# A change to a kernel

A Trainium2 kernel in Tile. Each change is traced through the code before it is run; then its result is given, and at the end why.

## The inputs

From the reference program:

~~~python
D_MODEL = 1024
BATCH = 1
SEQ = 1024
DEPTH = 1
DEC_BATCH = 1
DEC_SEQ = 64
PAST_LEN = 1024
CHUNK = 64
N_PREV_CHUNKS = 8
BAND_PAST = N_PREV_CHUNKS * CHUNK
BAND = BAND_PAST + CHUNK
HEAD_DIM = 64
H_A = 8
H_B = 8
WIDTH_A = H_A * HEAD_DIM
WIDTH_B = H_B * HEAD_DIM
MIX_WIDTH = WIDTH_A + WIDTH_B
IN_COLS = 3 * WIDTH_A + 3 * WIDTH_B + H_B
REL_CLIP = 128
Q_BLOCK = 128
N_MEM = 256
H_M = 4
HEAD_DIM_M = D_MODEL // H_M
D_FF = 2816
CONV_W = 3
EPS = 1e-6
kernel_name = "hybrid_chunk_band_fox_stream_step"
_drawn_inputs = setup_inputs
def setup_inputs(seed: int = 0) -> dict:
    key = jax.random.key(seed)
    ks = jax.random.split(key, 32)
    f32 = jnp.float32
    L = DEPTH
    la = min(BAND_PAST, PAST_LEN)
    def nrm(k, shape, scale=1.0):
        return jax.random.normal(k, shape, f32) * scale
    def gain(k, shape):
        return 1.0 + 0.1 * nrm(k, shape)
    return {
        'x_prompt': nrm(ks[0], (BATCH, SEQ, D_MODEL)),
        'x_sample': nrm(ks[1], (DEC_BATCH, DEC_SEQ, D_MODEL)),
        'cache_a_k': nrm(ks[2], (L, DEC_BATCH, la, H_A, HEAD_DIM)),
        'cache_a_v': nrm(ks[3], (L, DEC_BATCH, la, H_A, HEAD_DIM)),
        'cache_b_k': nrm(ks[4], (L, DEC_BATCH, PAST_LEN, H_B, HEAD_DIM)),
        'cache_b_v': nrm(ks[5], (L, DEC_BATCH, PAST_LEN, H_B, HEAD_DIM)),
        'cache_b_logf': jax.nn.log_sigmoid(3.0 + nrm(ks[6], (L, DEC_BATCH, PAST_LEN, H_B))),
        'cache_mem_k': nrm(ks[7], (L, DEC_BATCH, N_MEM, H_M, HEAD_DIM_M)),
        'cache_mem_v': nrm(ks[8], (L, DEC_BATCH, N_MEM, H_M, HEAD_DIM_M)),
        'state_conv': nrm(ks[9], (L, DEC_BATCH, CONV_W - 1, D_FF)),
        'mem_prompt': nrm(ks[10], (BATCH, N_MEM, D_MODEL)),
        'w_in': nrm(ks[11], (L, D_MODEL, IN_COLS), D_MODEL ** -0.5),
        'b_f': 3.0 + 0.1 * nrm(ks[12], (L, H_B)),
        'g_qa': gain(ks[13], (L, HEAD_DIM)),
        'g_ka': gain(ks[14], (L, HEAD_DIM)),
        'rel_bias': nrm(ks[15], (L, H_A, 2 * REL_CLIP + 1), 0.1),
        'g_qb': gain(ks[16], (L, HEAD_DIM)),
        'g_kb': gain(ks[17], (L, HEAD_DIM)),
        'w_o': nrm(ks[18], (L, MIX_WIDTH, D_MODEL), MIX_WIDTH ** -0.5),
        'g_norm1': gain(ks[19], (L, D_MODEL)),
        'g_norm2': gain(ks[20], (L, D_MODEL)),
        'g_mem': gain(ks[21], (L, D_MODEL)),
        'w_mq': nrm(ks[22], (L, D_MODEL, D_MODEL), D_MODEL ** -0.5),
        'w_mkv': nrm(ks[23], (L, D_MODEL, 2 * D_MODEL), D_MODEL ** -0.5),
        'g_mq': gain(ks[24], (L, HEAD_DIM_M)),
        'g_mk': gain(ks[25], (L, HEAD_DIM_M)),
        'w_mo': nrm(ks[26], (L, D_MODEL, D_MODEL), D_MODEL ** -0.5),
        'g_norm3': gain(ks[27], (L, D_MODEL)),
        'w_up': nrm(ks[28], (L, D_MODEL, 2 * D_FF), D_MODEL ** -0.5),
        'w_conv': nrm(ks[29], (L, CONV_W, D_FF), CONV_W ** -0.5),
        'b_conv': nrm(ks[30], (L, D_FF), 0.02),
        'w_down': nrm(ks[31], (L, D_FF, D_MODEL), D_FF ** -0.5),
    }
def setup_inputs(seed=0):
    import zlib
    import numpy as np
    out = dict(_drawn_inputs(seed))
    spreads = {}
    factors = {'cache_b_logf': 2.864,
     'g_qa': 7.228,
     'rel_bias': 8.0,
     'g_norm2': 4.99,
     'g_mq': 4.36,
     'b_conv': 5.477}
    for name, (base, spread) in spreads.items():
        noise = np.random.default_rng([zlib.crc32(name.encode()), seed]).standard_normal(out[name].shape)
        drawn = base * np.exp(spread * noise) if base else spread * noise
        out[name] = __import__('jax').numpy.asarray(drawn.astype(out[name].dtype))
    for name, factor in factors.items():
        out[name] = (out[name] * factor).astype(out[name].dtype)
    return out
~~~

## The kernel

This version passes the check below. Parts that the changes do not touch are left out, as marked.

~~~python
from contextlib import ExitStack
import concourse.bass as bass
import concourse.tile as tile
from concourse import mybir
from concourse._compat import with_exitstack
F32 = mybir.dt.float32
F32R = mybir.dt.float32r
ACT = mybir.ActivationFunctionType
ALU = mybir.AluOpType
AX = mybir.AxisListType
PSUM = bass.MemoryType.PSUM
DRAM = bass.MemoryType.DRAM
P = 128
T = 1024
S = 64
N = T + S
D = 1024
KT = 8
NT = T // P
# ... lines 20 to 27 left out
EPS = 1e-6
# ... lines 29 to 32 left out
H, Q = N // 2, N // 4
ROWS = (0, 4, 1, 5, 2, 6, 3, 7)
NG = NF // 2
@with_exitstack
def hybrid_step(ctx: ExitStack, tc: tile.TileContext, i: dict, o: dict):
    nc = tc.nc
    act, dve, pool, pe = nc.scalar, nc.vector, nc.gpsimd, nc.tensor
    def f32(ap):
        return ap.bitcast(F32)
    act.preload_act_table_set("natural_log_exp_and_others")
    const = ctx.enter_context(tc.tile_pool(name="const", bufs=1, side="left"))
    dram = ctx.enter_context(tc.tile_pool(name="dram", bufs=1, space=DRAM))
    ident = const.tile([P, P], F32, name="ident")
    pool.memset(ident, 0.0)
    pool.affine_select(out=ident, in_=ident, compare_op=ALU.not_equal, fill=1.0, base=0,
                       pattern=[[-1, P]], channel_multiplier=1)
    gcol = const.tile([P, 4, KT], F32, name="gcol")
    mhalf = const.tile([P, 4], F32, name="mhalf")
    dve.memset(mhalf, -0.5)
    gk = const.tile([P, 2, 64], F32, name="gk")
    gd = const.tile([P, 2, 2], F32, name="gd")
    bfb = const.tile([P, 8], F32, name="bfb")
# ... lines 55 to 61 stand in the diff
        y = pl.tile([rows, n], F32, name="rsq_y", bufs=3)
        a = pl.tile([rows, n], F32, name="rsq_a", bufs=3)
        act.activation(y, ms, ACT.Ln)
        act.activation(y, y, ACT.Exp, scale=-0.5)
        dve.tensor_tensor(a, ms, y, op=ALU.mult)
        dve.scalar_tensor_tensor(a, a, -0.5, y, op0=ALU.mult, op1=ALU.mult)
        dve.scalar_tensor_tensor(out, a, 1.5, y, op0=ALU.add, op1=ALU.mult)
# ... lines 69 to 81 stand in the diff
    wk = right.enter_context(tc.tile_pool(name="wk", bufs=1, side="right"))
    heads = ExitStack()
    wa = heads.enter_context(tc.tile_pool(name="wa", bufs=1, side="right"))
    def bank(tag):
        return ps.tile([P, 512], F32, name=tag, bufs=1 if tag in ("tq", "O") else 2)
    left = ExitStack()
    xp = left.enter_context(tc.tile_pool(name="xp", bufs=1, side="left"))
    wp = left.enter_context(tc.tile_pool(name="wp", bufs=1, side="left"))
    x2 = [xp.tile([P, KT, T], F32R, name=f"x{n}") for n in ("hi", "lo")]
    xs = xp.tile([P, KT, 2, S], F32R, name="xs")
    def load_w(p, k):
        nw = 392 if p == 0 else 384
        raw = wp.tile([P, 392], F32, name="wraw", bufs=4)
        nc.sync.dma_start(raw[:, :nw], i["w0"][k] if p == 0 else i["w1"][p - 1, k])
        return raw
    def split_w(p, k, raw):
        nw = 392 if p == 0 else 384
        hi = wp.tile([P, 392], F32R, name="whi", bufs=12)
        lo = wp.tile([P, 392], F32R, name="wlo", bufs=12)
        act.copy(hi[:, :nw], raw[:, :nw])
        e = dve if k % 2 and (p == 0 or k > 3) else pool
        e.tensor_tensor(lo[:, :nw], raw[:, :nw], f32(hi[:, :nw]), op=ALU.subtract)
        return hi, lo
    def split_x(hi, lo, raw, k, first):
        if k % 2 and first:
            pool.tensor_scalar(hi, raw, gcol[:, 0, k:k + 1], 1.0, op0=ALU.mult, op1=ALU.mult)
        else:
            act.activation(hi, raw, ACT.Copy, scale=gcol[:, 0, k:k + 1])
        dve.scalar_tensor_tensor(lo, raw, gcol[:, 0, k:k + 1], f32(hi), op0=ALU.mult, op1=ALU.subtract)
    def mem_stats():
        for t in range(2):
            xn = wk.tile([P, N], F32, name="s", bufs=4)
            nc.sync.dma_start(xn[:, :D], i["mem"][t * P:(t + 1) * P])
            act.activation(xn[:, :D], xn[:, :D], ACT.Square, scale=1.0 / 32, accum_out=msum[:, t:t + 1])
# ... lines 116 to 138 stand in the diff
            raw = f32(wk.tile([P, 4, 2, P], F32R, name=("pth", "ptl")[z], bufs=2)).rearrange("p k a t -> p k (a t)")
        else:
            raw = wk.tile([P, N], F32, name="s", bufs=4)[:, :4 * n].rearrange("p (k t) -> p k t", k=4)
        nc.sync.dma_start(raw, i["xT"][4 * z:4 * z + 4, :, c * 256:c * 256 + n].rearrange("k p t -> p k t"))
        return raw
    def split_col(c, k, raw):
        dst = [xs[:, k, a] for a in range(2)] if c == 4 else [a[:, k, c * 256:(c + 1) * 256] for a in x2]
# ... lines 146 to 155 stand in the diff
    wraws, xraws = [load_w(0, 0)], [wk.tile([P, N], F32, name="s", bufs=4)[:, :1024].rearrange("p (k t) -> p k t", k=4) for _ in range(2)]
    def load_x0(a, b):
        nc.sync.dma_start(xraws[a // 4][:, a % 4:a % 4 + b - a], i["xT"][a:b, :, 0:256].rearrange("k p t -> p k t"))
    load_x0(0, 2)
    nc.sync.dma_start(gcol, i["gcol"].rearrange("n p k -> p n k"))
    wraws.append(load_w(0, 1))
    load_x0(2, 4)
    wraws += [load_w(0, k) for k in (2, 3)]
    load_x0(4, 8)
    for k in (4, 6):
# ... lines 166 to 186 stand in the diff
        def __init__(self):
            self.kh = wa.tile([P, 2, 256], F32R, name="kh", bufs=5)
            self.kl = wa.tile([P, 2, 256], F32R, name="kl", bufs=5)
            self.v = wa.tile([P, 2, 2, 2, 64], F32R, name="v", bufs=5)
            self.q = wa.tile([P, 2, 256], F32R, name="q", bufs=2)
    groups = {}
    def squares(src, rows):
        sq = wk.tile([P, 256], F32, name="sq", bufs=2)
        act.activation(sq[:rows], src, ACT.Square, scale=0.125)
        return sq
    def qk_norm(p, sq, raw, eps_ap, rows):
        kind = p // 4
        m = wa.tile([P, 4], F32, name="m", bufs=3)
        r = wa.tile([P, 4], F32, name="r", bufs=3)
        dve.tensor_reduce(m[:rows], sq[:rows].rearrange("p (h d) -> p h d", h=4), axis=AX.X, op=ALU.add)
        qk = wa.tile([P, 4, 2, 64], F32, name="qk", bufs=2)
        if kind == 0:
            pool.tensor_scalar(m[:rows], m[:rows], eps_ap, 1.0, op0=ALU.add, op1=ALU.mult)
            pool.tensor_tensor(r[:rows], m[:rows], mhalf[:rows, 0:4], op=ALU.pow)
            pool.tensor_tensor(qk[:rows], raw[:rows, :256].rearrange("p (h o d) -> p h o d", h=4, o=1).broadcast_to([rows, 4, 2, 64]),
                               r[:rows].rearrange("p (h o d) -> p h o d", o=1, d=1).broadcast_to([rows, 4, 2, 64]), op=ALU.mult)
        else:
            dve.tensor_scalar(m[:rows], m[:rows], eps_ap, None, op0=ALU.add)
            pool.tensor_tensor(r[:rows], m[:rows], mhalf[:rows, 0:4], op=ALU.pow)
            for h in range(4):
                pool.tensor_scalar(qk[:rows, h],
                                   raw[:rows, h * 64:(h + 1) * 64].rearrange("p (o d) -> p o d", o=1).broadcast_to([rows, 2, 64]),
                                   r[:rows, h:h + 1], 1.0, op0=ALU.mult, op1=ALU.mult)
        ko = wa.tile([P, 2, 64], F32, name="ko", bufs=2)
        pool.tensor_tensor(ko[:rows], qk[:rows, 2:4].rearrange("p h a d -> p (h a d)")[:, 64:192].rearrange("p (h d) -> p h d", h=2),
                           gk[:rows, kind:kind + 1].broadcast_to([rows, 2, 64]), op=ALU.mult)
        return qk, ko.rearrange("p h d -> p (h d)")
    def gained(*items, at_once=False):
        for n, (hi, lo, src, g, rows) in enumerate(items):
            if n == 0 or not at_once:
                for h, _, s, e, _ in items if at_once else items[n:n + 1]:
                    act.activation(h, s, ACT.Copy, scale=e)
            dve.scalar_tensor_tensor(lo, src[rows], g[rows], f32(hi[rows]), op0=ALU.mult, op1=ALU.subtract)
# ... lines 225 to 242 left out
    def products(p, t):
        nw = 392 if p == 0 else 384
        pj = bank("pj")
# ... lines 246 to 249 left out
    def proj(p, t, pj):
# ... lines 251 to 253 left out
        raw = wa.tile([P, 256], F32, name="qkraw", bufs=2)
        act.copy(raw, pj[:, 0:256])
        sq = squares(pj[:, 0:256], P)
        vf = wa.tile([P, 2, 64], F32, name="vf", bufs=2)
        act.activation(vf.rearrange("p h d -> p (h d)"), pj[:, 256:384], ACT.Copy, scale=rstd1[:, t:t + 1])
        if p == 0:
            dve.scalar_tensor_tensor(flog[:, t], pj[:, 384:392], rstd1[:, t:t + 1], bfb, op0=ALU.mult, op1=ALU.add)
        qk = kflat = None
        def norm():
            nonlocal qk, kflat
            qk, kflat = qk_norm(p, sq, raw, eps1[:, t:t + 1], P)
            dve.tensor_copy(g.v[:, j, :, 0], vf)
            dve.tensor_tensor(g.v[:, j, :, 1], vf, f32(g.v[:, j, :, 0]), op=ALU.subtract)
        def turn():
            tq = bank("tq").rearrange("p (a b) -> p a b", a=4)
# ... lines 269 to 283 left out
    def proj_sample(p, subs):
        nw = 392 if p == 0 else 384
        pj = bank("pj")
# ... lines 287 to 292 left out
        sq = squares(sm[:, 0:256], S)
        vf = wa.tile([P, 2, 64], F32, name="vf", bufs=2)
        act.activation(vf[:S].rearrange("p h d -> p (h d)"), sm[:, 256:384], ACT.Copy, scale=rstd1[:S, 8:9])
        if p == 0:
            dve.scalar_tensor_tensor(flog[:S, 8], sm[:, 384:392], rstd1[:S, 8:9], bfb[:S], op0=ALU.mult, op1=ALU.add)
        qk = ko = None
        def norm():
            nonlocal qk, ko
            qk, ko = qk_norm(p, sq, sm, eps1[:S, 8:9], S)
# ... lines 302 to 310 left out
    def forget():
# ... lines 312 to 318 left out
        def logs():
            act.activation(z, fl, ACT.Abs)
            act.activation(z, z, ACT.Exp, scale=-1.0)
# ... lines 322 to 325 left out
            dve.tensor_tensor(c, c, u, op=ALU.mult)
            dve.tensor_tensor(z, z, c, op=ALU.subtract)
            dve.scalar_tensor_tensor(lf.rearrange("p t h -> p (t h)"), fl, 0.0, z, op0=ALU.min, op1=ALU.subtract)
            nc.sync.dma_start(o["logf"][0:T].rearrange("(t p) h -> p t h", p=P), lf[:, 0:NT])
            nc.sync.dma_start(o["logf"][T:N], lf[:S, NT])
        def turned(c0):
            nonlocal lt
            if c0 == 0:
                lt = wk.tile([P, N], F32, name="s", bufs=4)
            tp = bank("tq").rearrange("p (a b) -> p a b", a=4)
# ... lines 336 to 340 left out
            else:
                dve.tensor_copy(ls, tp[:8, 0, :S])
        def scan(n):
            nonlocal lt, cs
            cs = wk.tile([P, N], F32, name="s", bufs=4)
            if n == N:
                lt = wk.tile([P, N], F32, name="s", bufs=4)
                nc.sync.dma_start(lt[:8, 0:T], i["clogf"])
                dve.tensor_copy(lt[:8, T:N], ls)
            dve.tensor_tensor_scan(cs[:8, :n], lt[:8, :n], lt[:8, :n], 0.0, op0=ALU.add, op1=ALU.bypass)
            dve.tensor_scalar(lt[:8, :n], cs[:8, :n], -1.0, None, op0=ALU.mult)
            nc.sync.dma_start(negc if n == T else negs, lt[:8, :n])
        def back(n):
            tp = bank("tq").rearrange("p (a b) -> p a b", a=4)
            tf = tp.rearrange("p a b -> p (a b)")
            if n == T:
                for t in range(NT):
                    pe.transpose(tf[:, t * 8:t * 8 + 8], cs[:8, t * P:(t + 1) * P], ident[:8, :8])
                dve.tensor_copy(ctok.rearrange("p t h -> p (t h)"), tf[:, 0:64])
            else:
                pe.transpose(tf[:S, 0:8], cs[:8, T:N], ident[:8, :8])
                ev = tf[:S, 0:8].rearrange("p (q two) -> p q two", two=2)
# ... lines 363 to 370 stand in the diff
            if p < 4:
                t = wa.tile([P, T], F32, name="bias", bufs=2)[:, :640]
# ... lines 373 to 380 stand in the diff
                nc.sync.dma_start(t, negc[head:head + 1].broadcast_to([P, T]))
            bias[p, h] = t
    mixes = {}
    class Attn:
        def __init__(self, p, g, h):
            self.p, self.g, self.h = p, g, h
            self.lo = max(0, 2 * g - 4) if p < 4 else 0
        def window(self, j):
            t = 2 * self.g + j
            return (max(0, t - 4) if self.p < 4 else 0), t
        def scores(self):
            self.s = {}
            return [lambda: self.score(0), lambda: self.score(1)]
        def score(self, j):
            p, g, h = self.p, self.g, self.h
            w0, t = self.window(j)
            n = (t - w0 + 1) * P
            s = wk.tile([P, N], F32, name="s", bufs=4)
            self.s[j] = s
            if p >= 4:
                head = 2 * (p - 4) + h
                pool.tensor_scalar(s[:, :n], bias[p, h][:, :n], ctok[:, t, head:head + 1], 1.0, op0=ALU.add, op1=ALU.mult)
# ... lines 403 to 407 left out
            sp = ps.tile([P, 2, 512], F32, name="S", bufs=1).rearrange("p a b -> p (a b)")
# ... lines 409 to 416 left out
            mx = wk.tile([P, 1], F32, name="mx", bufs=4)
            sm = wk.tile([P, 1], F32, name="ssum", bufs=4)
            dve.tensor_tensor_reduce(out=s[:, :n], in0=sp[:, off:off + n], in1=b, scale=-1.0, scalar=BIG,
                                     op0=ALU.add, op1=ALU.min, accum_out=mx)
            act.activation(s[:, :n], s[:, :n], ACT.Exp, bias=mx, scale=-1.0, accum_out=sm)
            dve.reciprocal(sm, sm)
            if j or p < 4:
                pool.tensor_scalar(s[:, :n], s[:, :n], sm, 1.0, op0=ALU.mult, op1=ALU.mult)
            else:
                act.activation(s[:, :n], s[:, :n], ACT.Copy, scale=sm)
# ... lines 427 to 439 left out
        def turn(self, ch, j):
            if ch[0] not in self.pts:
                hi = wk.tile([P, 4, 2, P], F32R, name="pth", bufs=2)
                lo = wk.tile([P, 4, 2, P], F32R, name="ptl", bufs=2)
# ... lines 444 to 451 left out
            pt = bank("PT").rearrange("p (a b) -> p a b", a=4)
# ... lines 453 to 456 left out
        def sum(self, ch):
# ... lines 458 to 460 left out
            if first:
                self.op = bank("O")[:, :256].rearrange("p (a b) -> p a b", a=2)
# ... lines 463 to 469 left out
            if ch[-1] != self.last:
                return
            if h == 0:
                mixes[p, g] = wa.tile([P, 256], F32, name="mix", bufs=2)
            mix = mixes[p, g]
            tmp = wa.tile([64, 256], F32, name="otmp", bufs=2)
            of = op.rearrange("p a b -> p (a b)")
            act.copy(tmp, of[64:])
            dve.tensor_tensor(mix[h * 64:(h + 1) * 64], of[:64], tmp, op=ALU.add)
            if h == 1:
                nc.sync.dma_start(mixd[p, :, g * 256:(g + 1) * 256], mix)
    todo, late, turns, ends, extra, held = [], [], [], [], [], []
    def substeps(slow=False):
        sc = todo[0].scores() if todo else []
        va = late.pop(0).values() if late else []
        if todo:
            late.append(todo.pop(0))
        ns, ts = [x for x, _ in turns], [x for _, x in turns]
        turns.clear()
        first = held[:]
        held[:] = ts if slow else []
        r = first[:1] + ns + first[1:] + sc[:1] + ends if slow else first + sc[:1] + ends + ns
# ... lines 492 to 505 stand in the diff
            wt = nextw
        nextw, rawq = [], []
        if p:
            load_bias(p)
        for t in range(NT):
            subs = substeps(p == 0 and t < SLOW) if p or t != 1 else []
            if p == 0 and t in early:
                ahead, behind = early[t]()
                subs = subs[:t == 3] + ahead + subs[t == 3:] + behind
            if t == 0:
                subs = extra[:1] + subs[:2] + extra[1:] + subs[2:]
                extra = []
            elif forgetting:
                subs += forgetting.pop(0)
            if t % 2 == 0 and t:
                todo += [Attn(p, t // 2 - 1, h) for h in range(2)]
            if p == 0 and t < 2:
                opened = products(p, t) if t == 0 else opened
                if t:
                    pj, main = products(p, t)
                    weave([f for two in zip(opened[1], main) for f in two], subs)
                    turns += [proj(p, 0, opened[0]), proj(p, 1, pj)]
# ... lines 528 to 535 left out
            if np_:
                if t > 3:
                    nextw.append(split_w(np_, t - 4, rawq.pop(0)))
# ... lines 539 to 544 left out
        if np_:
            nextw += [split_w(np_, k, rawq.pop(0)) for k in range(4, 6)]
            extra = [lambda p=np_, k=k, w=nextw, r=rawq.pop(0): w.append(split_w(p, k, r)) for k in range(6, KT)]
# ... lines 548 to 551 left out
    mp = left.enter_context(tc.tile_pool(name="mp", bufs=1, side="left"))
    kmd = dram.tile([4, 2, P, 256], F32, name="kmd")
    vmd = dram.tile([2, P, T], F32, name="vmd")
    mem = [mp.tile([P, KT, 256], F32R, name=f"m{n}") for n in ("hi", "lo")]
    gmk = mp.tile([P, 256], F32, name="gmk")
    nc.sync.dma_start(gmk, i["g_mk"].broadcast_to([P, 256]))
    def load_mem(z):
        raw = wk.tile([P, N], F32, name="s", bufs=4)[:, :1024].rearrange("p (k t) -> p k t", k=4)
# ... lines 560 to 563 left out
        raw = mp.tile([P, 4, 256], F32, name="mwraw", bufs=2)
        nc.sync.dma_start(raw.rearrange("p k c -> p (k c)"), i["w_mkv"][n, z])
        wraw[n, z] = raw
    def split_wm(n, y):
        raw = wraw[n, y // 2][:, 2 * (y % 2):2 * (y % 2) + 2]
# ... lines 569 to 573 left out
    wraw, wm, mpj = {}, {}, {}
    def mem_piece(n, t, c):
        if c == 0:
            mpj[n, t] = bank("pj")
# ... lines 578 to 583 left out
    def mem_end(n, t):
        pj = mpj.pop((n, t))[:, :256]
        if n == 7:
            kv = wk.tile([P, 256], F32, name="sq", bufs=2)
# ... lines 588 to 592 left out
        if n < 4:
            ms = mp.tile([P, 1], F32, name="mms", bufs=2)
            r = mp.tile([P, 1], F32, name="mr", bufs=2)
            sq = wk.tile([P, 256], F32, name="sq", bufs=2)
            act.activation(sq, pj, ACT.Square, scale=1.0 / 16, accum_out=ms)
            dve.tensor_scalar(ms, ms, emem[:, t:t + 1], None, op0=ALU.add)
            rsq(mp, ms, r, 1)
            dve.scalar_tensor_tensor(kv, pj, r, gmk, op0=ALU.mult, op1=ALU.mult)
            nc.sync.dma_start(o["mk"][rows_, cols], kv)
        else:
            act.activation(kv, pj, ACT.Copy, scale=rmem[:, t:t + 1])
# ... lines 604 to 610 left out
    def mem_turn(n, t):
        kv = kvs.pop((n, t))
        if n < 4:
            tq = bank("PT").rearrange("p (a b) -> p a b", a=4)
            for c in range(2):
                pe.transpose(tq[:, c], kv[:, c * P:(c + 1) * P], ident)
            kt = mp.tile([P, 2, P], F32, name="kt", bufs=2)
            dve.tensor_copy(kt, tq[:, 0:2])
            nc.sync.dma_start(kmd[n].rearrange("d p t -> p d t")[:, :, t * P:(t + 1) * P], kt)
    class Sample:
        def __init__(self, p):
            self.p = p
            self.ctx = 512 if p < 4 else T
            self.nc = self.ctx // 512
            self.ck, self.cv = (i["cak"], i["cav"]) if p < 4 else (i["cbk"], i["cbv"])
        def load(self):
            p, n = self.p, self.ctx + S
            self.qd = mq.tile([S, 4, P], F32, name="sqd", bufs=2)
            nc.sync.dma_start(self.qd.rearrange("t h d -> t (h d)"), sqk[p])
            self.vraw = mq.tile([S, 2, 64], F32, name="svn", bufs=2)
            nc.sync.dma_start(self.vraw.rearrange("t h d -> t (h d)"), sv[p])
            b = self.s = wk.tile([P, N], F32, name="s", bufs=4)
# ... lines 633 to 639 stand in the diff
            for h in range(2):
                raw = mq.tile([P, T], F32, name="kraw", bufs=3)[:, :self.ctx]
                nc.sync.dma_start(raw, self.ck[2 * (p % 4) + h])
                self.kraw.append(raw)
            for c in range(self.nc):
                raw = mq.tile([P, 4, 2, 64], F32, name="vraw", bufs=3)
                self.loaded = nc.sync.dma_start(raw.rearrange("p k h d -> p (k h d)"), self.cv[p % 4, c])
                self.craw.append(raw)
        def prep(self):
            p = self.p
            self.vn = mq.tile([S, 2, 2, 64], F32R, name="svh", bufs=2)
            dve.tensor_copy(self.vn[:, :, 0], self.vraw)
            pool.tensor_tensor(self.vn[:, :, 1], self.vraw, f32(self.vn[:, :, 0]), op=ALU.subtract)
            tq = bank("tq").rearrange("p (a b) -> p a b", a=4)
            for x in range(4):
                pe.transpose(tq[:, x, :S], self.qd[:, x], ident[:S, :S])
            self.z = zq[SAMPLES.index(p) % 2]
            self.q = self.z[:, 0:4:3]
            self.kn = [mq.tile([P, 2, S], F32R, name=f"skn{x}", bufs=2) for x in range(2)]
            gained((self.q, self.z[64:, 0:4:3], tq[:, 0:2, :S], gd[:, p // 4, 0:1], LOWER),
                   (self.kn[0], self.kn[1], tq[:, 2:4, :S], gd[:, p // 4, 1:2], ALL))
            if p >= 4:
                b = self.s
                pool.tensor_scalar(b, b, stok[:, p - 4:p - 3], 1.0, op0=ALU.add, op1=ALU.mult)
                for h in range(2):
                    r = slice(h * S, h * S + S)
                    pool.affine_select(out=b[r, T:N], in_=b[r, T:N], compare_op=ALU.is_ge, fill=NEG, base=0,
                                       pattern=[[-1, S]], channel_multiplier=1)
        def splitk(self, h):
            k = self.kraw.pop(0)
# ... lines 670 to 676 left out
        def splitv(self):
            for c in range(self.nc):
                raw = self.craw.pop(0)
# ... lines 680 to 683 left out
        def score(self):
            n, b = self.ctx, self.s
            mx = wk.tile([P, 2], F32, name="smx", bufs=2)
            sp = ps.tile([P, 2, 512], F32, name="S", bufs=1)
            sn = bank("tq").rearrange("p (a b) -> p a b", a=4)
# ... lines 689 to 696 left out
            dve.tensor_tensor_reduce(out=b[:, :n], in0=sf[:, :n], in1=b[:, :n], scale=-1.0, scalar=BIG,
                                     op0=ALU.add, op1=ALU.min, accum_out=mx[:, 0:1])
            dve.tensor_tensor_reduce(out=b[:, n:n + S], in0=sn[:, 0, :S], in1=b[:, n:n + S], scale=-1.0, scalar=BIG,
                                     op0=ALU.add, op1=ALU.min, accum_out=mx[:, 1:2])
            n += S
            m1 = wk.tile([P, 1], F32, name="mx", bufs=4)
            sm = wk.tile([P, 1], F32, name="ssum", bufs=4)
            dve.tensor_tensor(m1, mx[:, 0:1], mx[:, 1:2], op=ALU.min)
            act.activation(b[:, :n], b[:, :n], ACT.Exp, bias=m1, scale=-1.0, accum_out=sm)
            self.r = sm
            dve.reciprocal(sm, sm)
        def turn(self, c):
# ... lines 709 to 712 left out
            pt = bank("PT").rearrange("p (a b) -> p a b", a=4)
            hi = wk.tile([P, 4, 2, P], F32R, name="pth", bufs=2)[:, :, c % 2]
            lo = wk.tile([P, 4, 2, P], F32R, name="ptl", bufs=2)[:, :, c % 2]
# ... lines 716 to 720 left out
        def sum(self, c):
# ... lines 722 to 730 left out
            if last:
                t = wk.tile([P, 64], F32, name="st", bufs=2)
                self.u = wk.tile([P, 64], F32, name="su", bufs=2)
                for h in range(2):
                    r = slice(h * S, h * S + S)
                    act.activation(t[r], self.op[r, h * P + 64:h * P + P], ACT.Copy, scale=self.r[r])
                    dve.scalar_tensor_tensor(self.u[r], self.op[r, h * P:h * P + 64], self.r[r], t[r], op0=ALU.mult, op1=ALU.add)
        def out(self):
            tq = bank("PT").rearrange("p (a b) -> p a b", a=4)
# ... lines 740 to 743 left out
    line = []
# ... lines 745 to 778 left out
    zq = [mq.tile([P, 4, S], F32R, name=f"sq{x}") for x in range(2)]
# ... lines 780 to 786 left out
    srcs = [i[n][m][:, 4 * c:4 * c + 4] for n, ms in (("w_o", range(8)), ("w_mq", range(8)), ("w_mo", ROWS), ("w_mo", ROWS)) for m in ms for c in range(2)]
    class Stream:
# ... lines 789 to 792 left out
                raw = self.pl.tile([P, 4, P], F32, name="raw", bufs=3)
                nc.sync.dma_start(raw, srcs[self.n + len(self.raws)])
                self.raws.append(raw)
        def upto(self, n):
            while self.n < min(n, len(srcs)):
                raw = self.raws.pop(0)
# ... lines 799 to 805 left out
        def done(self, j):
            self.tiles.pop(j)
# ... lines 808 to 820 left out
    class Product:
# ... lines 822 to 824 left out
        def out(self):
            if self.t is None:
                self.t = bank(self.tag)
# ... lines 828 to 830 left out
    def parts(pl, name):
        return [[pl.tile([P, N + 4], F32R, name=f"{name}{x}{k}")[:, :N] for k in range(KT)] for x in range(2)]
# ... lines 833 to 866 left out
    for x in range(len(samples) + 1):
# ... lines 868 to 887 left out
        elif ha:
            main = pieces[4:] + [f for two in zip(split[1], first[1].pieces) for f in two]
# ... lines 890 to 898 left out
    for k in range(KT):
        act.copy(mixr[0][k][:, T:N], smix[:, k])
        dve.tensor_tensor(mixr[1][k][:, T:N], smix[:, k], f32(mixr[0][k][:, T:N]), op=ALU.subtract)
    rest.close()
    right.close()
    x1d = dram.tile([8, P, N], F32, name="x1d")
    xd = dram.tile([8, P, N], F32, name="x2d")
    hb = ctx.enter_context(tc.tile_pool(name="hb", bufs=1, side="right"))
    pl = ctx.enter_context(tc.tile_pool(name="pl", bufs=1, side="right"))
# ... lines 908 to 912 left out
    def tmp(tag, shape):
        if tag in ("vSh", "vSl"):
            return pl.tile([P, 2, Q], F32R, name=tag)[:, :, :shape[2]]
        return pl.tile(shape, F32R, name=tag, bufs=BUFS.get(tag, 1))
    def row(tag, n=384):
        shape = [P, 2, 384] if tag in ("qhi", "qlo", "sq", "pth", "ptl") else [P, 2, Q if tag in ("vSh", "vSl") else 256]
        return f32(tmp(tag, shape)).rearrange("p a b -> p (a b)")[:, :n]
# ... lines 920 to 924 left out
    def project(j, x, order, firsts, res, out, nxt, gi, accs, after):
        acc = [row(tag) for tag in accs]
        for n, (m, c) in enumerate(order):
            c0, cn = CHUNKS[c]
            xr = row(("qhi", "pth", "qhi", "ptl", "sq")[n % 5], 768)
# ... lines 930 to 936 left out
            else:
                g = Product(j + 2 * m, x, c, c == 2, "PT" if firsts and n < 4 else "pj")
# ... lines 939 to 943 left out
            act.activation(hi, xo, ACT.Copy, scale=gcol[:, gi, m:m + 1])
            dve.scalar_tensor_tensor(lo, xo, gcol[:, gi, m:m + 1], f32(hi), op0=ALU.mult, op1=ALU.subtract)
            if m == 0:
                act.activation(acc[c][:, :cn], xo, ACT.Square, scale=1.0 / 32)
            else:
                sq = row("qlo", cn)
                act.activation(sq, xo, ACT.Square, scale=1.0 / 32)
                pool.tensor_tensor(acc[c][:, :cn], acc[c][:, :cn], sq, op=ALU.add)
# ... lines 952 to 956 left out
    h2 = [[t[:, k] for k in range(KT)] for t in (hq.tile([P, KT, N], F32R, name=x) for x in ("hhi", "hlo"))]
    def after_o(c, acc):
        c0, cn = CHUNKS[c]
        st = bank("PT").rearrange("p (t z) -> p t z", z=2)
        for t in range(3):
            rows = min(P, cn - t * P)
            pe.matmul(st[:rows, t], acc[:, t * P:t * P + rows], ones[:, 0:2], start=True, stop=True)
            dve.tensor_scalar(e2[:rows, 3 * c + t:3 * c + t + 1], st[:rows, t, 0:1], EPS, EPS, op0=ALU.add, op1=ALU.mult)
# ... lines 965 to 969 left out
    dve.tensor_scalar(gq, gq, 1.0 / 16, None, op0=ALU.mult)
# ... lines 971 to 986 left out
    def split_kv(h, what):
        raw = kvraw.pop((h, what))
# ... lines 989 to 991 left out
    class Mem:
# ... lines 993 to 997 left out
        def query(self):
            self.q = [tmp(x, [P, 2, 384]) for x in ("qhi", "qlo")]
            self.sq = f32(tmp("sq", [P, 2, 384]))
            h, cn = self.h, self.cn
            r = []
            for d in range(2):
                g = Product(16 + 4 * h + 2 * d, h2, self.c, self.c == 2)
                def end(d=d, g=g):
                    g = g.t[:, :cn]
                    act.activation(self.q[0][:, d, :cn], g, ACT.Copy, scale=gq[:, d:d + 1])
                    dve.scalar_tensor_tensor(self.q[1][:, d, :cn], g, gq[:, d:d + 1], f32(self.q[0][:, d, :cn]),
                                             op0=ALU.mult, op1=ALU.subtract)
                    act.activation(self.sq[:, d, :cn], g, ACT.Square, scale=1.0 / 16)
                    if d:
                        pool.tensor_tensor(self.sq[:, 0, :cn], self.sq[:, 0, :cn], self.sq[:, 1, :cn], op=ALU.add)
                r += g.pieces[:-1] + [lambda g=g, end=end: (g.pieces[-1](), end())]
            return r
        def norm(self):
            st = bank("PT").rearrange("p (t z) -> p t z", z=2)
            ms = pl.tile([P, 3], F32, name="ms", bufs=2)
            self.r = pl.tile([P, 3], F32, name="r", bufs=2)
            for t, rows in enumerate(self.rows):
                pe.matmul(st[:rows, t], self.sq[:, 0, t * P:t * P + rows], ones[:, 0:2], start=True, stop=True)
            if self.rows[2] < P:
                dve.memset(ms, 1.0)
                dve.tensor_tensor(ms[:, 0:2], st[:, 0:2, 0], e2[:, 3 * self.c:3 * self.c + 2], op=ALU.add)
                dve.tensor_tensor(ms[:S, 2:3], st[:S, 2, 0:1], e2[:S, 8:9], op=ALU.add)
            else:
                dve.tensor_tensor(ms, st[:, 0:3, 0], e2[:, 3 * self.c:3 * self.c + 3], op=ALU.add)
            rsq(pl, ms, self.r, 3)
        def score(self, t):
            if t == 0:
                self.sp = ps.tile([P, 2, 512], F32, name="S", bufs=1)
                self.s, self.sps = {}, {}
            sp = self.sp[:, t, :256] if t < 2 else bank("O")[:, :256]
# ... lines 1033 to 1043 left out
        def soft(self, t):
# ... lines 1045 to 1048 left out
            dve.tensor_scalar(mx[:rows], mx[:rows], r, -1.0, op0=ALU.mult, op1=ALU.mult)
            act.activation(s[:rows], sp[:rows], ACT.Exp, bias=mx[:rows], scale=r, accum_out=sm[:rows])
            dve.reciprocal(sm[:rows], sm[:rows])
            pool.tensor_scalar(s[:rows], s[:rows], sm[:rows], 1.0, op0=ALU.mult, op1=ALU.mult)
        def turn(self, t):
            if t == 0:
                self.pts = [bank("PT") for _ in range(2)]
# ... lines 1056 to 1063 left out
        def value(self, d):
            op = bank(("O", "tq")[d])
# ... lines 1066 to 1120 left out
    def like(ap, src):
        return ap if len(src.shape) == 2 else halves(ap)
    def long_row(tag):
        return row(tag, 768)[:, :H]
    def evict_mo(m, z, q0, q1, src, x):
# ... lines 1126 to 1128 left out
        if m == ROWS[0]:
            if accs[z] is None:
                accs[z] = long_row(("sq", "pth")[z])
            act.activation(accs[z][:, q0:q1], x, ACT.Square, scale=1.0 / 32)
        else:
            sq = long_row("qlo")[:, :q1 - q0]
            act.activation(sq, x, ACT.Square, scale=1.0 / 32)
            (dve if z and m == ROWS[-1] else pool).tensor_tensor(accs[z][:, q0:q1], accs[z][:, q0:q1], sq, op=ALU.add)
# ... lines 1137 to 1139 left out
    def gained_parts(m, hi, lo, x):
        act.activation(hi, x, ACT.Copy, scale=g3[m])
        dve.scalar_tensor_tensor(lo, x, g3[m], f32(hi), op0=ALU.mult, op1=ALU.subtract)
# ... lines 1143 to 1160 left out
    ps = ctx.enter_context(tc.tile_pool(name="ps2", bufs=1, space=PSUM, reuse_waits="tile"))
    class Slots:
        def __init__(self, makers):
            self.free = [(m, None) for m in makers]
        def take(self):
            make, x = self.free.pop(0)
# ... lines 1167 to 1170 left out
    def norm3(z):
# ... lines 1172 to 1175 left out
        rs[z] = long_row(("ptl", "sq")[z])
        dve.tensor_scalar(halves(a), both(w), EPS, None, op0=ALU.add)
        act.activation(y, a, ACT.Ln)
        act.activation(y, y, ACT.Exp, scale=-0.5)
        dve.tensor_tensor(a, a, y, op=ALU.mult)
        dve.scalar_tensor_tensor(a, a, -0.5, y, op0=ALU.mult, op1=ALU.mult)
        dve.scalar_tensor_tensor(rs[z], a, 1.5, y, op0=ALU.add, op1=ALU.mult)
# ... lines 1183 to 1186 left out
        return stream.pl.tile([P, 4, P], F32 if tag == "raw" else F32R, name=tag, bufs=3 if tag == "raw" else 4).rearrange("p k c -> p (k c)")
# ... lines 1188 to 1199 left out
    def load_more():
        while raws.free and loads:
            n, q = loads.pop(0)
# ... lines 1203 to 1230 left out
    def product(key, what, a, k, rights, begin, end):
# ... lines 1232 to 1236 left out
        for z in range(2):
            for j in range(k):
                for x, (p, b) in enumerate(SPLIT):
                    pe.matmul(w[:, z, :Q], a(p, j), rights[j][b][:, z * Q:z * Q + Q],
                              start=fresh and begin and j == 0 and x == 0, stop=final and end and j == k - 1 and x == 2, skip_group_check=True)
# ... lines 1242 to 1247 left out
    def t_sums(m, x):
        j = m % 4
        if m < 4:
            t = t12[j] = f32(pl.tile([P, 2, Q], F32R, name=("vSh", "vSl")[j % 2])).rearrange("p a b -> p (a b)")
            dve.scalar_tensor_tensor(t, x, g3[m], told[j], op0=ALU.mult, op1=ALU.subtract)
            two_parts(*quarter_of("12", j), t)
        else:
            t = t12[j]
            dve.scalar_tensor_tensor(t, x, g3[m], t, op0=ALU.mult, op1=ALU.subtract)
# ... lines 1257 to 1263 left out
    for n, m in enumerate(ROWS):
        x = long_row("qhi")
        nc.sync.dma_start(x, x1d[m, :, H:N])
# ... lines 1267 to 1278 left out
    gr = late_left.enter_context(tc.tile_pool(name="gr", bufs=1, side="left", reuse_waits="tile"))
    tsum["M7"] = [tuple(gr.tile([P, H], F32R, name=f"t3{j}{p}")[:, :H] for p in range(2)) for j in range(4)]
    gps, ts = ([gr.tile([P, N + 4], F32, name=f"{x}{z}") for z in range(2)] for x in ("gp", "t"))
# ... lines 1282 to 1297 left out
    ad = dram.tile([NF, P, N], F32, name="ad")
    SEGMENTS = (((0, H, 2),), ((0, T - H, 2), (T - H, H, 4)))
    def add(out, w, t, op=ALU.add):
        dve.tensor_tensor(halves(out), both(w), halves(t), op=op)
    class Gate:
# ... lines 1303 to 1305 left out
        def into(self, r, z, w, t):
# ... lines 1307 to 1310 left out
            if t is None:
                add(gp[:, 2:2 + H], w, rs[0], ALU.mult)
            elif z == 0:
                add(gp[:, 2:2 + H], w, t)
            else:
# ... lines 1316 to 1318 left out
                dve.tensor_tensor(gp[:, T + 4:N + 4], w[:, 1, T - H - Q:Q], t[:, T - H:H], op=ALU.add)
# ... lines 1320 to 1322 left out
        def conv(self, r):
            f, gp, t = self.f[r], gps[r], ts[r]
            for z in range(2):
                if r == 0 or z:
                    for a, b, s in SEGMENTS[z]:
                        dst = gp[:, z * H + a + s:z * H + b + s]
                        dve.tensor_tensor(dst, dst, rs[z][:, a:b], op=ALU.mult)
            pool.tensor_copy(cv[:, f, 0:2], gp[:, T:T + 2])
            pool.tensor_copy(cv[:, f, 2:4], gp[:, N + 2:N + 4])
            act.activation(t[:, 0:N + 2], gp[:, 0:N + 2], ACT.Identity, scale=cw[:, f, 0:1], bias=cw[:, f, 3:4])
            for j in range(1, 3):
                dve.scalar_tensor_tensor(t[:, 0:N + 2], gp[:, j:N + 2 + j], cw[:, f, j:j + 1], t[:, 0:N + 2],
                                         op0=ALU.mult, op1=ALU.add)
            act.activation(t[:, 0:N + 2], t[:, 0:N + 2], ACT.Silu)
            for z in range(2):
                for a, b, s in SEGMENTS[z]:
                    dst = t[:, z * H + a + s - 2:z * H + b + s - 2]
                    dve.tensor_tensor(dst, dst, rs[z][:, a:b], op=ALU.mult)
    gates = [Gate(n) for n in range(0, NF, 2)]
    kept = {}
    def value(gate, r, z, w, t):
        g = ts[r]
        for a, b, s in SEGMENTS[z]:
            dst = g[:, z * H + a + s - 2:z * H + b + s - 2]
            if w is not None:
                add(dst, w, dst, ALU.mult)
            else:
                dve.tensor_tensor(dst, t[:, a:b], dst, op=ALU.mult)
            nc.sync.dma_start(ad[gate.f[r], :, z * H + a:z * H + b], dst)
    def finish(n, what, w):
# ... lines 1353 to 1358 left out
        t = kept.pop((n, other), None)
# ... lines 1360 to 1368 left out
        if what != "M7":
            wides.give(chains.pop((n, CHAIN[what])))
    prepared = 3
    for g, (n, what) in enumerate(order):
        hi_lo = ops.pop((n, what))
# ... lines 1374 to 1388 left out
    tall = [gp.rearrange("p (z c) -> p z c", z=2)[:, z, :H] for gp in gps + ts for z in range(2)]
# ... lines 1390 to 1401 left out
    sums = [row("qlo", 768)[:, :512], row("qlo", 768)[:, :512]] + [row(x, 768)[:, :512] for x in ("pth", "ptl", "sq")]
    sums += [f32(flat(x)) for x in ("vSh", "vSl", "vPh", "vPl", "kSh", "kSl")]
# ... lines 1404 to 1408 left out
    def load_sum(f):
        s = 2 * NG + f
        downs[s, "A21"] = sums[f]
        nc.sync.dma_start(sums[f], i["w_down"][f, :, 512:1024])
    def load_a():
        while loads:
# ... lines 1415 to 1420 left out
            loads.pop(0)
# ... lines 1422 to 1426 left out
    def sum_down(s):
# ... lines 1428 to 1431 left out
        S = sums[f]
        a = {x: downs.pop((s, x)) for x in NEEDS[what]}
# ... lines 1434 to 1439 left out
        for x in ("A22",) if what == "M5" else ("A11",) if what == "M3" else ():
            raws.give(a.pop(x))
    def prepare_down(s):
# ... lines 1443 to 1445 left out
        S = sums[f]
# ... lines 1447 to 1497 left out
    for s, (what, f) in enumerate(steps):
# ... lines 1499 to 1514 left out
        for m in range(4):
            two = [(x, z) for x in ((s,) if f < NG - 2 else (s, s + 1)) for z in range(2)]
            for x, z in sorted(two, key=lambda v: v[1]) if m == 3 and what == "M4" else two:
                la, ra = down_ops[x]
                first, final = steps[x][1] == 0, steps[x][1] == NG - 1
                if True:
                    for y, (p, b) in enumerate(SPLIT):
                        pe.matmul(ws[m][:, z, :Q], la[p][:, m * P:(m + 1) * P], ra[b][:, z * Q:z * Q + Q],
                                  start=first and y == 0 and what in opening, stop=final and y == 2 and what in closing, skip_group_check=True)
            if f == NG - 2:
                finish_down(what, m, ws[m])
        for x in ((s,) if f < NG - 2 else (s, s + 1)):
            la, ra = down_ops.pop(x)
# ... lines 1528 to 1534 left out
        for _ in range(len(later[what]) and 1):
            later[what].pop(0)()
# ... lines 1537 to 1554 left out
def _pack(x):
    import numpy as np
    a = {k: np.asarray(v) for k, v in x.items()}
    xn = np.concatenate([a["x_prompt"][0], a["x_sample"][0]], 0)
    r = {"xn": xn, "xT": xn.T.reshape(8, 128, 1088)}
# ... lines 1560 to 1571 left out
    r["table"] = np.pad(a["rel_bias"][0], ((0, 0), (0, 512)), mode="edge")[:, ::-1]
# ... lines 1573 to 1608 left out
def kernel(**inputs):
# ... lines 1610 to 1616 left out
    for name, a in packed.items():
        arrays[f"in_{name}_dram"] = a
        i[name] = nc.dram_tensor(f"in_{name}_dram", a.shape, _mybir.dt.from_np(a.dtype), kind="ExternalInput").ap()
    for name, shape in _OUTS.items():
        o[name] = nc.dram_tensor(f"out_{name}_dram", shape, _mybir.dt.float32, kind="ExternalOutput").ap()
# ... lines 1622 to 1625 left out
~~~

## The check

Each version is built for the chip and then run in the instruction-level simulator with its race detector on. The run must end, and the outputs must be finite and agree with the reference within bounds. A version can fail by a data race, a semaphore race, a deadlock, NaN or inf, wrong values, a read of memory that it has not written, or a refusal by the build. The simulator fills memory that was never written with NaN and refuses most reads of bytes that still belong to an earlier tile. Tile gives a tile its slot at its first write; tiles of one tag take their slots in the order in which the code first writes them, while other ready work may be reordered; a deadlock over slots is found when the kernel is built.

## Change 1, to the kernel above

~~~diff
--- before.py
+++ after.py
@@ -55,7 +55,7 @@
     mixd = dram.tile([8, P, T], F32, name="mixd")
     sqk = dram.tile([8, S, 512], F32, name="sqk")
     sv = dram.tile([8, S, P], F32, name="sv")
-    rows = dram.tile([8, P, 769], F32, name="rows")
+    rows = dram.tile([8, S, 769], F32, name="rows")
     negc = dram.tile([8, T], F32, name="negc")
     negs = dram.tile([8, N], F32, name="negs")
     def rsq(pl, ms, out, n, rows=P):
@@ -69,13 +69,13 @@
     small = ctx.enter_context(tc.tile_pool(name="small", bufs=1, side="left"))
     rstd1 = small.tile([P, 9], F32, name="rstd1")
     eps1 = small.tile([P, 9], F32, name="eps1")
-    ssq = small.tile([P, 9], F32, name="ssq")
+    two = small.tile([P, 2], F32, name="two")
     flog = small.tile([P, 9, 8], F32, name="flog")
     ctok = small.tile([P, NT, 8], F32, name="ctok")
     stok = small.tile([P, 4], F32, name="stok")
     msum, rmem, emem = (small.tile([P, 2], F32, name=x) for x in ("msum", "rmem", "emem"))
     dve.memset(flog, 0.0)
-    dve.memset(ssq, 1.0)
+    dve.memset(two, 1.0)
     right = ExitStack()
     banks = ExitStack()
     ps = banks.enter_context(tc.tile_pool(name="ps", bufs=1, space=PSUM))
@@ -116,23 +116,26 @@
         dve.tensor_scalar(msum, msum, EPS, None, op0=ALU.add)
         rsq(wk, msum, rmem, 2)
         dve.tensor_scalar(emem, msum, EPS, None, op0=ALU.mult)
-    xns = {}
-    def load_stats(t):
-        rows = P if t < NT else S
-        xn = xns[t] = wk.tile([P, N], F32, name="s", bufs=4)
-        nc.sync.dma_start(xn[:rows, :D], i["xn"][t * P:t * P + rows])
-    def stats(t):
-        rows = P if t < NT else S
-        if t not in xns:
-            load_stats(t)
-        xn = xns.pop(t)
-        act.activation(xn[:rows, :D], xn[:rows, :D], ACT.Square, scale=1.0 / 32, accum_out=ssq[:rows, t:t + 1])
-    def stats_end(t0, t1):
-        ms = wk.tile([P, 9], F32, name="ms1", bufs=2)
-        n = t1 - t0
-        dve.tensor_scalar(ms[:, :n], ssq[:, t0:t1], EPS, None, op0=ALU.add)
-        rsq(wk, ms[:, :n], rstd1[:, t0:t1], n)
-        dve.tensor_scalar(eps1[:, t0:t1], ms[:, :n], EPS, None, op0=ALU.mult)
+    sums = {}
+    def square(c, z, raw):
+        n = raw.shape[1] * raw.shape[2]
+        sq = sums[c, z] = wk.tile([P, N], F32, name="s", bufs=4)[:, :n].rearrange("p (k t) -> p k t", k=4)
+        act.activation(sq, raw, ACT.Square, scale=1.0 / 32)
+    def stats(c):
+        n, rows = (2, P) if c < 4 else (1, S)
+        st = bank("PT")[:, :4].rearrange("p (t z) -> p t z", z=2)
+        for z in range(2):
+            sq = sums.pop((c, z))
+            for k in range(4):
+                for t in range(n):
+                    pe.matmul(st[:rows, t], sq[:, k, t * rows:t * rows + rows], two, start=z + k + t == 0,
+                              stop=z == 1 and k == 3 and t == n - 1, skip_group_check=True)
+        ms = wk.tile([P, 2], F32, name="ms1", bufs=2)
+        if rows < P:
+            dve.memset(ms, 1.0)
+        dve.tensor_scalar(ms[:rows, :n], st[:rows, :n, 0], EPS, None, op0=ALU.add)
+        rsq(wk, ms[:, :n], rstd1[:, 2 * c:2 * c + n], n)
+        dve.tensor_scalar(eps1[:, 2 * c:2 * c + n], ms[:, :n], EPS, None, op0=ALU.mult)
     def load_x(c, z):
         n = 256 if c < 4 else S
         if c in (1, 2):
@@ -146,10 +149,10 @@
         split_x(*dst, raw[:, k % 4], k, c == 0)
     def columns(c, z, raw=None):
         raw = raw or load_x(c, z)
-        return [lambda k=k: split_col(c, k, raw) for k in range(4 * z, 4 * z + 4)]
+        return [lambda k=k: split_col(c, k, raw) for k in range(4 * z, 4 * z + 4)] + [lambda: square(c, z, raw)]
     def load_rows(p):
         for head in range(2 * p, 2 * p + 2):
-            nc.sync.dma_start(rows[head], i["table"][head:head + 1].broadcast_to([P, 769]))
+            nc.sync.dma_start(rows[head], i["table"][head:head + 1].broadcast_to([S, 769]))
     warm = bank("tq")
     for _ in range(WARM):
         pe.transpose(warm[:, :P], ident, ident)
@@ -166,21 +169,19 @@
         raw = wa.tile([P, T], F32, name="bias", bufs=2)[:, :784].rearrange("p (k c) -> p k c", k=2)
         nc.sync.dma_start(raw, i["w0"][k:k + 2].rearrange("k p c -> p k c"))
         wraws += [raw[:, 0], raw[:, 1]]
-    for t in range(2):
-        load_stats(t)
     xraws += [load_x(1, z) for z in range(2)]
     wt = []
     for k in range(KT):
         wt.append(split_w(0, k, wraws[k]))
         split_col(0, k, xraws[k // 4])
+    for z in range(2):
+        square(0, z, xraws[z])
     nc.sync.dma_start(bfb, i["b_f"].broadcast_to([P, 8]))
     for d in range(2):
         nc.sync.dma_start(gd[d * 64:(d + 1) * 64], i["gqkT"])
     for kind in range(2):
         nc.sync.dma_start(gk[:, kind], i["gqk"][kind, 1:2].broadcast_to([P, 64]))
     xraws += [load_x(2, z) for z in range(2)]
-    for t in (2, 3):
-        load_stats(t)
     load_rows(0)
     ramp = [len(nc.cur_bb.bb.instructions)]
     class Group:
@@ -363,8 +364,8 @@
                 dve.tensor_copy(stok[0:S], ev[:, :, 0])
                 act.copy(stok[S:P], ev[:, :, 1])
         return [[logs]] + [[lambda a=a: turned(a)] for a in (0, 4, 8)] + [[lambda: scan(T)], [lambda: back(T), lambda: scan(N)], [lambda: back(N)]]
-    def toeplitz(head, q, n, c=0):
-        return bass.AP(rows.tensor, rows.offset + head * P * 769 + 128 + 769 * c, [[768, q], [1, n]])
+    def toeplitz(head, n):
+        return bass.AP(rows.tensor, rows.offset + head * S * 769 + 128, [[768, S], [1, n]])
     bias = {}
     def load_bias(p):
         for h in range(2):
@@ -373,8 +374,8 @@
                 head = 2 * p + h
                 dve.memset(t[0:64, 576:640], NEG)
                 dve.memset(t[64:128, 0:64], NEG)
-                nc.sync.dma_start(t[0:64, 0:576], toeplitz(head, 64, 576))
-                nc.sync.dma_start(t[64:128, 64:640], toeplitz(head, 64, 576, 64))
+                nc.sync.dma_start(t[0:64, 0:576], toeplitz(head, 576))
+                nc.sync.dma_start(t[64:128, 64:640], toeplitz(head, 576))
             else:
                 t = wa.tile([P, T], F32, name="bias", bufs=2)
                 head = 2 * (p - 4) + h
@@ -492,14 +493,14 @@
         r += va[:1] + sc[1:] + va[1:-1] + ([] if slow else ts)
         ends[:] = va[-1:]
         return [f for f in r if f]
-    def norms(*ts):
-        return [lambda t=t: stats(t) for t in ts] + [lambda: stats_end(ts[0], ts[-1] + 1)]
     def scale_gain():
         dve.tensor_scalar(gd[:, :, 0], gd[:, :, 0], 0.125, None, op0=ALU.mult)
-    early = {1: lambda: (norms(0, 1) + columns(1, 0, xraws[2]), []),
-             2: lambda: (columns(1, 1, xraws[3]), [scale_gain] + norms(2, 3) + columns(2, 0, xraws[4]) + [lambda: load_bias(0)]),
-             3: lambda: (columns(2, 1, xraws[5]), norms(4, 5)), 4: lambda: ([], columns(3, 0)), 5: lambda: ([], columns(3, 1) + norms(6)),
-             6: lambda: ([], norms(7, 8) + columns(4, 0) + columns(4, 1))}
+    def norms(c):
+        return [lambda: stats(c)]
+    early = {1: lambda: (norms(0) + columns(1, 0, xraws[2]), []),
+             2: lambda: (columns(1, 1, xraws[3]), norms(1) + [scale_gain] + columns(2, 0, xraws[4]) + [lambda: load_bias(0)]),
+             3: lambda: (columns(2, 1, xraws[5]), norms(2)), 4: lambda: ([], columns(3, 0)), 5: lambda: ([], columns(3, 1) + norms(3)),
+             6: lambda: ([], columns(4, 0) + columns(4, 1) + norms(4))}
     forgetting = []
     for p, np_ in zip(PAIRS, PAIRS[1:] + (None,)):
         if p:
@@ -633,7 +634,7 @@
             for h in range(2):
                 r = slice(h * S, h * S + S)
                 if p < 4:
-                    nc.sync.dma_start(b[r, :n], toeplitz(2 * p + h, S, n))
+                    nc.sync.dma_start(b[r, :n], toeplitz(2 * p + h, n))
                 else:
                     nc.sync.dma_start(b[r, :n], negs[2 * (p - 4) + h:2 * (p - 4) + h + 1].broadcast_to([S, n]))
             self.kraw, self.craw, self.kc, self.vc = [], [], {}, []
~~~

### Trace

1. The hunks in order.
- `rows` (DRAM) shrinks from [8, 128, 769] to [8, 64, 769].
- `ssq` [128, 9] becomes `two` [128, 2] F32, memset to 1.0.
- `load_stats`, `stats(t)` and `stats_end` go. New are `square` (a tile of tag "s", ScalarE Square) and `stats(c)` (fp32 matmuls into a "PT" bank, `ms1` [128, 2], `rsq`).
- `columns` gains a trailing `square(c, z, raw)`.
- `load_rows` broadcasts to 64 rows.
- Ramp: four `load_stats` calls go, and `square(0, z, xraws[z])` is added.
- `toeplitz` loses `q` and `c`.
- `load_bias` and `Sample.load` use the new signature.
- `early` is reordered around `norms(c)`.

2. Toeplitz values and bounds. Element (r, j) sits at head·64·769 + 128 + 768r + j = base + 769r + (128 + j − r), that is row r, column 128 + j − r. With r in 0..63 and n = 576 the column runs from 65 to 703, inside 769. All rows are the same broadcast, so the old `c=64` offset read the same values that rows 0..63 hold now. The highest address for head 7 is 7·49216 + 128 + 63·768 + 575 = 393,599, below 393,728. `Sample.load` with p < 4 has n = 512 + 64 = 576, the same pattern. Values and bounds agree.

3. Statistics. `sq[:, k, t*rows:...]` is lhsT [128 features, rows tokens], and `two` is [128, 2] of ones. The output `st[:rows, t]` is the sum over features of (x/32)². Eight k-tiles give sum(x²)/1024, the mean square. `raw` is the ungained xT, since the gain enters only in `split_x`. Chunk c holds tokens 256c onward, so columns 2c and 2c+1 of `rstd1` match tiles t = 2c, 2c+1. For c = 4, n = 1 fills column 8. Both operands are F32, in SBUF, with the output in PSUM, which is legal for TensorE.

4. PSUM flags. Can the two interleaved groups spoil each other? The order is (z0,k0,t0) with start, then (z0,k0,t1) without. The Trainium skill, PSUM, states that a first matmul clears the written-bits of its whole bank on the quadrants it writes, and that a later group on disjoint columns then overwrites on its first write. Columns 0:2 and 2:4 are disjoint. All matmuls of one call write the same partitions (128, or 64 for c = 4). The 16 matmuls are issued within one lambda, and the tile holds its slot until `dve.tensor_scalar` reads it, so no other start lands in that bank. The sums are correct.

5. Rows 64..127 for c = 4. `dve.memset(ms, 1.0)` writes all of `ms`, then `ms[:64, :1]` is overwritten from `st[:64, :1, 0]`, which the matmuls wrote. `rsq` and `eps1` read 128 written rows, so no NaN arises there. `two` is memset before any matmul reads it.

6. Trace order of `sums.pop`. stats(0) runs at t=1, after the ramp squares. stats(1) is in `behind` at t=2, after square(1,0) from t=1 and square(1,1) in `ahead`. stats(2) at t=3 follows square(2,0) and square(2,1). stats(3) follows `columns(3, 1)`, and stats(4) follows both of its column lists. Every key exists if `weave` keeps list order; its lines are left out.

7. Are `rstd1` and `eps1` written before their readers? `proj(p, 0)` and `proj(p, 1)` follow the weave at t=1 that contains stats(0). Columns 2,3 are written at t=2, columns 4,5 at t=3, columns 6,7 at t=5, and column 8 at t=6, each no later than the step of its first tile. Column 2 was also written in `behind` at t=2 before the change, and `proj` for t ≥ 2 stands in left-out lines. Columns 6,7 and 8 keep or improve their timing.

8. Slots of "s" (bufs=4) in the ramp. `xraws[0]` and `xraws[1]` take two slots at their DMAs. Chunks 1 and 2 use "pth" and "ptl". sq(0,0) and sq(0,1) take the third and fourth, so every ramp write finds a slot. The raws are released once their splits and squares finish.

9. Slots at t=1 and t=2. stats(0) releases both sq(0,·), and sq(1,0) takes a freed raw slot. At t=2 `substeps` runs before `todo +=`, so there are no scores yet. sq(1,1) is written, stats(1) frees both, and sq(2,0) is written. At most two or three are live.

10. t=3. `todo` holds Attn(0,0,0) and Attn(0,0,1), so score(0) and score(1) write tiles A0 and A1. Live are sq(2,0), sq(2,1), A0 and A1, exactly four. stats(2) needs only the two sq tiles and a "PT" slot. `late` was empty, so no Attn.turn holds "PT" yet. Both sq tiles are freed without depending on later "s" writes.

11. t=4. `early[4]()` calls `load_x(3, 0)` eagerly, so raw R30 is first written before the substeps run. Live: A0, A1, R30. score(0) of the second head writes B0, the fourth. `substeps` returns `va[:1] + sc[1:] + va[1:-1]`, so B1 comes after the first values step of A and before the rest. Does B1 wait on something behind it on its own engine? The candidates for release are A0, A1 (read by the transposes in `turn`) and R30. R30's readers now include square(3,0), which itself needs a later "s" slot. So B1 needs A0 or A1 freed, and sq(3,0) needs the other. Group 0 has window (0,0) for j=0 and (0,1) for j=1, a single chunk of key tiles. A's turns depend on A's softmax and on "PT", "pth" and "ptl" slots, not on B1. The raws of chunk 2 in "pth"/"ptl" were released at t=3, and Tile may run ready work ahead. Both slots arrive. The body of `values` is left out.

12. t=5, the tightest point. Live on entry: B0, B1, sq(3,0), with R30 released after its square. R31 takes the fourth slot. New writes are C0, C1 (Attn(0,1,0)), then sq(3,1). C0 and C1 take the slots of B0 and B1 once B's turns run, and these do not depend on C. Then C0, C1, sq(3,0) and R31 are live, and sq(3,1) needs a fifth slot. sq(3,0) is released only by stats(3), whose matmuls for z=0 read it first. These need only a "PT" bank and sq(3,0), not sq(3,1). So the z=0 matmuls can run, free sq(3,0), and hand the slot to sq(3,1). The dependency has no cycle, given reordering of ready work.

13. t=6. R40 and R41 are written eagerly while C0 and C1 are live, which makes four. D0 and D1 take C's slots after C's turns. Then R40, R41, D0 and D1 are live, and sq(4,0) needs a slot. R40 is released only after square(4,0), and R41 only after square(4,1), which is written later still. So sq(4,0) must wait for D0 or D1. Their turns are traced at t=7 and need D's softmax, "PT" and "pth"/"ptl". Does stats(4) hold them up? It takes one of two "PT" slots at its first write, which needs sq(4,0). Tiles of one tag are first written in code order, and the "PT" tile of stats(4) is traced at t=6, before the "PT" tiles of D's turns at t=7. The cycle is: D's turn waits for the first write of stats(4)'s bank, which waits for sq(4,0), which waits for an "s" slot held by D0, D1, R40 and R41. Is there a score at t=6? Two Attn objects are added at t=2 and at t=4, and one is consumed at each of t=3, 4, 5, 6, so D = Attn(0,1,1) is scored at t=6 ahead of `behind`. The old code had no "PT" tile in this path, and its raws were released by the splits alone.

14. Weighing. Values, bounds, flags and initialisation close in steps 2 to 7. Step 13 finds all four "s" slots held, each waiting on sq(4,0) directly, through the write order of "s" or through the "PT" write order. This holds on every schedule, and the build finds slot deadlocks. The forecast is a deadlock reported at build.

Verdict before the run: it deadlocks (chance of passing: 10 in 100).

### Result

The version deadlocked.

~~~text
DeadlockException: Deadlock detected!
Tile bias_1230 (needed by I-1231, InstMemset from kernel.py::375) is waiting for a slot of tag 'bias' (without tag= or offset=, a tile's tag is its name) of pool 'wa' (bufs=2); all of that tag's slots are held by bias_420, bias_425.
Tile s_909 (needed by I-910, InstActivation from kernel.py::123) is waiting for a slot of tag 's' (without tag= or offset=, a tile's tag is its name) of pool 'wk' (bufs=4); all of that tag's slots are held by s_811, s_813, s_841, s_876.
Tile wraw_1092 (needed by I-1093, InstDMACopy from kernel.py::95) is waiting for a slot of tag 'wraw' (without tag= or offset=, a tile's tag is its name) of pool 'wp' (bufs=4); all of that tag's slots are held by wraw_563, wraw_668, wraw_809, wraw_965.
Tile S_1044 (needed by I-1045, InstMatmult from kernel.py::417) is waiting for a slot of tag 'S' (without tag= or offset=, a tile's tag is its name) of pool 'ps' (bufs=1); all of that tag's slots are held by S_986.
Tile pj_1504 (needed by I-1505, InstMatmult from kernel.py::249) is waiting for a slot of tag 'pj' (without tag= or offset=, a tile's tag is its name) of pool 'ps' (bufs=2); all of that tag's slots are held by pj_1240, pj_1369.
If the tiles on a line above must be live at the same time, raise bufs= for their tag or give some of them another tag.
  line 1623, in kernel: with _tile.TileContext(nc) as tc:
~~~

## Trying a fix

Step 13 found it: `s_909`, first written by `I-910` on `square`'s activation line, is `sq(4,0)`; its holders `s_811`, `s_813`, `s_841`, `s_876` fit R40, R41, D0, D1. The other waits likely follow. Squaring in place removes the extra tile.

~~~diff
--- before.py
+++ after.py
@@ -119,7 +119,6 @@
     sums = {}
     def square(c, z, raw):
-        n = raw.shape[1] * raw.shape[2]
-        sq = sums[c, z] = wk.tile([P, N], F32, name="s", bufs=4)[:, :n].rearrange("p (k t) -> p k t", k=4)
-        act.activation(sq, raw, ACT.Square, scale=1.0 / 32)
+        sums[c, z] = raw
+        act.activation(raw, raw, ACT.Square, scale=1.0 / 32)
     def stats(c):
         n, rows = (2, P) if c < 4 else (1, S)
~~~

Every square follows the four splits of its raw, so overwriting is safe. At t=6 R40, R41, D0 and D1 fill four slots, no fifth is asked for, and `stats(4)` can write its bank. The risk is raws held until `stats`, in "pth" and "ptl" too; those sums precede the first attention turns. Left-out lines could hide a second fault, but the odds are good. Chance of passing: 85 in 100.

The patched version passed the check.

The run confirms that squaring in place ends the deadlock and keeps the outputs within the check's bounds; the patched version was not run on a chip. The patch cures the fault and takes back only the separate square tile of the change. Each square now waits for all reads by its splits, and each raw stays until `stats` has read it. That the other waits followed fits the pass, though no run isolated them.

## Why change 1 failed

The check's rule decides the case: tiles of one tag are first written in code order, so the `bank("PT")` of `stats(4)` comes before those of the later `turn` calls that free the score tiles. The message names no "PT" wait, so this link rests on the code.

In the kernel before the change, the column raws were freed by `split_col` alone.

On a chip. The build stops while the instructions are being ordered, so no program exists and nothing reaches a chip.

The trace in hindsight. Step 13 decided it, and the pass of the patched version, which takes away just the extra tile, fits its reading.

Step 13, which carries the verdict, holds. Two details elsewhere are false: step 12 calls t=5 the tightest point, while step 13 rightly finds t=6 tighter, and the 16 matmuls of step 4 are 8 for c = 4.

Steps 6, 7, 11, 12 and 13 rested on left-out lines (`weave`, `values`, the `proj` calls). The "PT" link of step 13 stays unnamed in the message. The patched version keeps the Toeplitz reads, the `stats` matmuls and the `early` order, which supports steps 2 to 7 in the simulator only.

To carry over. When a change adds a tile to a tag, count that tag's live tiles against `bufs` at each step where the new tile is first written. Where all slots are held, check whether every holder's release lies behind the new tile, directly or through some other order, such as the write order of some tag; one holder that can be released first is enough.
